# A change to a kernel

A Trainium2 kernel in Tile for eight cores. Each change is traced through the code before it is run; then its result is given, and at the end why.

## The reference

~~~python
import math
import jax, jax.numpy as jnp
from jax import lax
import numpy as np
D_MODEL = 2048
BATCH = 1
SEQ = 256
DEPTH = 1
DIFF_HEADS = 8
DIFF_HEAD_DIM = 64
DIFF_V_DIM = 2 * DIFF_HEAD_DIM
DIFF_WIDTH = DIFF_HEADS * DIFF_V_DIM
SWA_Q_HEADS = 16
SWA_KV_HEADS = 4
SWA_GROUP = SWA_Q_HEADS // SWA_KV_HEADS
SWA_HEAD_DIM = 64
SWA_WIDTH = SWA_Q_HEADS * SWA_HEAD_DIM
SWA_KV_WIDTH = SWA_KV_HEADS * SWA_HEAD_DIM
WINDOW = 128
Q_BLOCK = 128
D_FF = 5504
NORM_EPS = 1e-6
N_BRANCHES = 2
NEG_INF = -1e30
COL_SIZES = (DIFF_WIDTH, DIFF_WIDTH, DIFF_WIDTH, SWA_WIDTH, SWA_KV_WIDTH, SWA_KV_WIDTH, N_BRANCHES * D_MODEL)
IN_COLS = DIFF_WIDTH * 3 + SWA_WIDTH + 2 * SWA_KV_WIDTH + N_BRANCHES * D_MODEL
kernel_name = "hybrid_diffattn_swa_sink_gated_macaron"
def rmsnorm(x, g):
    xf = x.astype(jnp.float32)
    y = xf * lax.rsqrt(jnp.mean(xf * xf, axis=-1, keepdims=True) + NORM_EPS)
    return (y * g.astype(jnp.float32)).astype(x.dtype)
def alibi_slopes(n):
    return jnp.asarray(2.0 ** (-8.0 * np.arange(1, n + 1) / n), dtype=jnp.float32)
def swiglu(h, w_in, w_out):
    gu = h @ w_in
    g, u = jnp.split(gu, 2, axis=-1)
    return (jax.nn.silu(g) * u) @ w_out
def diff_attention(q, k, v, lam_params, subln, lam_init):
    B, S = q.shape[0], q.shape[1]
    nb = S // Q_BLOCK
    scale = DIFF_HEAD_DIM ** -0.5
    q = q.reshape(B, S, DIFF_HEADS, 2, DIFF_HEAD_DIM) * scale
    k = k.reshape(B, S, DIFF_HEADS, 2, DIFF_HEAD_DIM)
    v = v.reshape(B, S, DIFF_HEADS, DIFF_V_DIM)
    lp = lam_params.astype(jnp.float32)
    lam = jnp.exp(jnp.sum(lp[0] * lp[1])) - jnp.exp(jnp.sum(lp[2] * lp[3])) + lam_init
    slopes = alibi_slopes(DIFF_HEADS)
    k_pos = jnp.arange(S, dtype=jnp.int32)
    qb = jnp.moveaxis(q.reshape(B, nb, Q_BLOCK, DIFF_HEADS, 2, DIFF_HEAD_DIM), 1, 0)
    def body(args):
        qi, i = args
        s = jnp.einsum('bqhcd,bkhcd->bhcqk', qi, k).astype(jnp.float32)
        q_pos = i * Q_BLOCK + jnp.arange(Q_BLOCK, dtype=jnp.int32)
        dist_i = q_pos[:, None] - k_pos[None, :]
        dist = dist_i.astype(jnp.float32)
        bias = -slopes[:, None, None, None] * dist
        s = jnp.where(dist_i >= 0, s + bias, NEG_INF)
        p = jax.nn.softmax(s, axis=-1)
        a = p[:, :, 0] - lam * p[:, :, 1]
        return jnp.einsum('bhqk,bkhe->bqhe', a.astype(v.dtype), v)
    o = lax.map(body, (qb, jnp.arange(nb, dtype=jnp.int32)))
    o = jnp.moveaxis(o, 0, 1).reshape(B, S, DIFF_HEADS, DIFF_V_DIM)
    o = rmsnorm(o, subln) * (1.0 - lam_init)
    return o.reshape(B, S, DIFF_WIDTH)
def swa_attention(q, k, v, sinks):
    B, S = q.shape[0], q.shape[1]
    nb = S // Q_BLOCK
    scale = SWA_HEAD_DIM ** -0.5
    qb = (q * scale).reshape(B, nb, Q_BLOCK, SWA_KV_HEADS, SWA_GROUP, SWA_HEAD_DIM)
    kb = k.reshape(B, nb, Q_BLOCK, SWA_KV_HEADS, SWA_HEAD_DIM)
    vb = v.reshape(B, nb, Q_BLOCK, SWA_KV_HEADS, SWA_HEAD_DIM)
    pad = ((0, 0), (1, 0), (0, 0), (0, 0), (0, 0))
    kk = jnp.concatenate([jnp.pad(kb, pad)[:, :-1], kb], axis=2)
    vv = jnp.concatenate([jnp.pad(vb, pad)[:, :-1], vb], axis=2)
    s = jnp.einsum('bnqkgd,bnskd->bnkgqs', qb, kk).astype(jnp.float32)
    blk = jnp.arange(nb, dtype=jnp.int32)[:, None]
    q_pos = blk * Q_BLOCK + jnp.arange(Q_BLOCK, dtype=jnp.int32)[None, :]
    k_pos = blk * Q_BLOCK - Q_BLOCK + jnp.arange(2 * Q_BLOCK, dtype=jnp.int32)[None, :]
    dist_i = q_pos[:, :, None] - k_pos[:, None, :]
    mask = (dist_i >= 0) & (dist_i < WINDOW) & (k_pos[:, None, :] >= 0)
    slopes = alibi_slopes(SWA_Q_HEADS).reshape(SWA_KV_HEADS, SWA_GROUP)
    bias = -slopes[None, :, :, None, None] * dist_i.astype(jnp.float32)[:, None, None]
    s = jnp.where(mask[None, :, None, None], s + bias[None], NEG_INF)
    sink = jnp.broadcast_to(sinks.astype(jnp.float32).reshape(1, 1, SWA_KV_HEADS, SWA_GROUP, 1, 1),
                            s.shape[:-1] + (1,))
    p = jax.nn.softmax(jnp.concatenate([s, sink], axis=-1), axis=-1)[..., :-1]
    o = jnp.einsum('bnkgqs,bnskd->bnqkgd', p.astype(vv.dtype), vv)
    return o.reshape(B, S, SWA_WIDTH)
def setup_float32(seed: int = 0) -> dict:
    key = jax.random.key(0)
    ks = jax.random.split(key, 20)
    f32 = jnp.float32
    def w(k, shape, fan_in):
        return jax.random.normal(k, shape, f32) * (fan_in ** -0.5)
    def gain(k, dim):
        return 1.0 + 0.02 * jax.random.normal(k, (DEPTH, dim), f32)
    return {
        "x": jax.random.normal(ks[0], (BATCH, SEQ, D_MODEL), f32),
        "ffn1_norm_pre": gain(ks[1], D_MODEL),
        "ffn1_w_in": w(ks[2], (DEPTH, D_MODEL, 2 * D_FF), D_MODEL),
        "ffn1_w_out": w(ks[3], (DEPTH, D_FF, D_MODEL), D_FF),
        "ffn1_norm_post": gain(ks[4], D_MODEL),
        "mix_norm_pre": gain(ks[5], D_MODEL),
        "w_in": w(ks[6], (DEPTH, D_MODEL, IN_COLS), D_MODEL),
        "diff_lambda": 0.1 * jax.random.normal(ks[7], (DEPTH, 4, DIFF_HEAD_DIM), f32),
        "diff_subln": gain(ks[8], DIFF_V_DIM),
        "swa_sinks": 0.5 * jax.random.normal(ks[9], (DEPTH, SWA_Q_HEADS), f32),
        "w_branch_diff": w(ks[10], (DEPTH, DIFF_WIDTH, D_MODEL), DIFF_WIDTH),
        "w_branch_swa": w(ks[11], (DEPTH, SWA_WIDTH, D_MODEL), SWA_WIDTH),
        "w_out": w(ks[12], (DEPTH, D_MODEL, D_MODEL), D_MODEL),
        "mix_norm_post": gain(ks[13], D_MODEL),
        "ffn2_norm_pre": gain(ks[14], D_MODEL),
        "ffn2_w_in": w(ks[15], (DEPTH, D_MODEL, 2 * D_FF), D_MODEL),
        "ffn2_w_out": w(ks[16], (DEPTH, D_FF, D_MODEL), D_FF),
        "ffn2_norm_post": gain(ks[17], D_MODEL),
    }
def reference_float32(x, ffn1_norm_pre, ffn1_w_in, ffn1_w_out, ffn1_norm_post, mix_norm_pre, w_in,
              diff_lambda, diff_subln, swa_sinks, w_branch_diff, w_branch_swa, w_out,
              mix_norm_post, ffn2_norm_pre, ffn2_w_in, ffn2_w_out, ffn2_norm_post):
    split_idx = []
    acc = 0
    for c in COL_SIZES[:-1]:
        acc += c
        split_idx.append(acc)
    for l in range(DEPTH):
        lam_init = 0.8 - 0.6 * math.exp(-0.3 * l)
        h = rmsnorm(x, ffn1_norm_pre[l])
        x = x + 0.5 * rmsnorm(swiglu(h, ffn1_w_in[l], ffn1_w_out[l]), ffn1_norm_post[l])
        h = rmsnorm(x, mix_norm_pre[l])
        proj = h @ w_in[l]
        dq, dk, dv, sq, sk, sv, gates = jnp.split(proj, split_idx, axis=-1)
        B, S = x.shape[0], x.shape[1]
        sk = sk.reshape(B, S, SWA_KV_HEADS, SWA_HEAD_DIM)
        sv = sv.reshape(B, S, SWA_KV_HEADS, SWA_HEAD_DIM)
        ya = diff_attention(dq, dk, dv, diff_lambda[l], diff_subln[l], lam_init) @ w_branch_diff[l]
        yb = swa_attention(sq, sk, sv, swa_sinks[l]) @ w_branch_swa[l]
        ga, gb = jnp.split(gates, 2, axis=-1)
        y = (jax.nn.sigmoid(ga) * ya + jax.nn.sigmoid(gb) * yb) @ w_out[l]
        x = x + rmsnorm(y, mix_norm_post[l])
        h = rmsnorm(x, ffn2_norm_pre[l])
        x = x + 0.5 * rmsnorm(swiglu(h, ffn2_w_in[l], ffn2_w_out[l]), ffn2_norm_post[l])
    return x
_drawn_inputs = setup_float32
def setup_float32(seed=0):
    import zlib
    import numpy as np
    out = dict(_drawn_inputs(seed))
    spreads = {}
    factors = {'ffn1_norm_pre': 3.036,
     'ffn1_norm_post': 4.606,
     'diff_subln': 11.218,
     'swa_sinks': 17.708,
     'mix_norm_post': 10.917,
     'ffn2_norm_pre': 18.579,
     'ffn2_norm_post': 117.278}
    for name, (base, spread) in spreads.items():
        noise = np.random.default_rng([zlib.crc32(name.encode()), seed]).standard_normal(out[name].shape)
        drawn = base * np.exp(spread * noise) if base else spread * noise
        out[name] = __import__('jax').numpy.asarray(drawn.astype(out[name].dtype))
    for name, factor in factors.items():
        out[name] = (out[name] * factor).astype(out[name].dtype)
    return out
def setup_inputs():
    return {k: jnp.asarray(v).astype(jnp.bfloat16) for k, v in setup_float32(0).items()}
def reference(**inputs):
    out = reference_float32(**{k: v.astype(jnp.float32) for k, v in inputs.items()})
    return jax.tree.map(lambda v: v.astype(jnp.bfloat16), out)
~~~

## The kernel

This version passes the check below. Parts that the changes do not touch are left out, as marked.

~~~python
import math
import numpy as np
import concourse.bass as bass
from concourse import mybir
BF = mybir.dt.bfloat16
F32 = mybir.dt.float32
ACT = mybir.ActivationFunctionType
OP = mybir.AluOpType
AX = mybir.AxisListType
ET = mybir.EngineType
P = 128
NKT = 16
def pos(k):
    return (k % 2) * 8 + k // 2
DFF = 688
NJ = 6
EPS = 1e-6
ALL8 = ("core_a", "core_b", "hbm")
def input_shard_spec():
    return {
        "ffn1_w_out": (None, ALL8, None),
        "ffn2_w_out": (None, ALL8, None),
        "w_branch_diff": (None, None, ALL8),
        "w_branch_swa": (None, None, ALL8),
        "w_out": (None, ALL8, None),
        "swa_sinks": (None, ALL8),
    }
# ... lines 28 to 41 left out
def _consts_bf():
    import ml_dtypes
    c = np.zeros((P, 400), np.float32)
    c[:, 0:128] = np.eye(P)
    c[:, 128:256] = 1.0
    for p in range(P):
        c[p, 256 + p % 16] = 1.0
    e = np.zeros((P, 8, P), np.float32)
    for c_ in range(8):
        for p in range(P):
            e[p, c_, c_ * 16 + p % 16] = 1.0
    return np.concatenate([c[:, :272], e.reshape(P, 1024)], 1).astype(ml_dtypes.bfloat16)
def _own_sel():
    import ml_dtypes
    c = np.zeros((8, P, 16), np.float32)
    for r in range(8):
        for t in range(16):
            c[r, 16 * r + t, t] = 1.0
    return c.reshape(8 * P, 16).astype(ml_dtypes.bfloat16)
def kernel(tc, ins, outs):
    nc = tc.nc
    pid = nc.partition_id()
    out = outs[0]
    bias_d = nc.inline_tensor(_bias_table(), name="bias_tab")
# ... lines 66 to 74 left out
    ):
        def pa(dtype=F32):
            return ps.tile([P, 512 if dtype == F32 else 1024], dtype, tag="a", bufs=6, name="pa")
        def po(dtype=F32):
            return ps.tile([P, 512 if dtype == F32 else 1024], dtype, tag="o", bufs=2, name="po")
        loads = []
        def ld(out, in_, depth=None):
            d = nc.sync.dma_start(out=out, in_=in_)
            if depth is not None and len(loads) >= depth:
                tc.add_manual_dep(d.ins, loads[-depth].ins.name,
                                  mybir.DependencyInfo(mybir.DependencyClass.Sync, mybir.DependencyReason.DATA),
                                  reason="bounded load queue")
            loads.append(d)
        cbf = per.tile([P, 1296], BF, name="cbf")
        graw = per.tile([80, 128], BF, name="graw")
        xr = [per.tile([P, 2048], BF, name=f"xr{h}") for h in range(2)]
        W1 = [per.tile([P, 2, DFF], BF, name=f"w1_{k}") for k in range(NKT)]
        WR = per.tile([P, NKT, 2, 64], BF, name="wr")
        W2 = [per.tile([P, 2048], BF, name=f"w2_{j}") for j in range(NJ)]
        bias = per.tile([P, 3, 256], F32, name="bias")
        own = per.tile([P, 16], BF, name="own")
        subln = per.tile([P, 128], BF, name="subln")
        lamr = per.tile([P, 256], BF, name="lamr")
        snk = per.tile([P, 2], BF, name="snk")
        WM = [per.tile([P, 4, 1152], BF, name=f"wm{g}") for g in range(4)]
        WO = per.tile([P, 2, 2048], BF, name="wo")
        gains = per.tile([P, 96], F32, name="gains")
        gperm = per.tile([P, 96], F32, name="gperm")
        gpp = per.tile([P, 2, 16], F32, name="gpp")
        gfin = per.tile([P, 256], BF, name="gfin")
        XT = [per.tile([P, NKT, P], BF, name=f"xt{h}") for h in range(2)]
        RB = [per.tile([P, P], F32, name=f"rb{h}") for h in range(2)]
        RR0 = [per.tile([P, 1], F32, name=f"rr{h}") for h in range(2)]
        XRES = [per.tile([P, NKT, 16], F32, name=f"xres{h}") for h in range(2)]
        identf = per.tile([P, P], F32, name="identf")
        onesf = per.tile([P, P], F32, name="onesf")
        modf = per.tile([P, P], F32, name="modf")
        cst = per.tile([P, 4], F32, name="cst")
        KT = per.tile([P, 2, 2, P], BF, name="kt_all")
        QZ = [per.tile([P, 4, P], BF, name=f"qz{h}") for h in range(2)]
        VV = per.tile([P, 2, 192], BF, name="vv")
        GT = [per.tile([P, 4, P], F32, name=f"gt{h}") for h in range(2)]
        RCV = [per.tile([P, 2048], BF, name=f"rcv{h}") for h in range(2)]
        HB = [per.tile([P, 2048], BF, name=f"hb{h}") for h in range(2)]
        OBT = [per.tile([P, 2048], BF, name=f"ob{h}") for h in range(2)]
        RBX = [[per.tile([P, P], F32, name=f"rbx{s}{h}") for h in range(2)] for s in range(2)]
        OB = [t[:].rearrange("p (r f) -> p r f", r=8) for t in OBT]
        FB = HB
        YP = xr
        WB = [XT[i][:].rearrange("p k t -> p (k t)").rearrange("p (r c) -> p r c", r=8) for i in range(2)]
# ... lines 125 to 128 left out
        def warm(n):
            o = po()
            for _ in range(n):
                nc.tensor.matmul(o[:], wz[:, 0:P], wz, start=True, stop=True)
        nc.scalar.dma_start(out=graw[0:16, :], in_=ins["ffn1_norm_pre"][0, :].rearrange("(k d) -> k d", k=16))
        ld(cbf[:, 0:272], cbf_d[:, 0:272])
        for q in range(2):
            ld(xr[0][:, q * 1024:(q + 1) * 1024], x[0, 0:128, q * 1024:(q + 1) * 1024])
        for i, n in enumerate(["ffn1_norm_post", "mix_norm_pre", "mix_norm_post", "ffn2_norm_pre"]):
            nc.scalar.dma_start(out=graw[16 * i + 16:16 * i + 32, :], in_=ins[n][0, :].rearrange("(k d) -> k d", k=16))
        nc.scalar.preload_act_table_set("natural_log_exp_and_others")
        HT = [per.tile([P, NJ, P], BF, name=f"ht{h}") for h in range(2)]
# ... lines 141 to 144 left out
        for h in range(2):
            nc.gpsimd.memset(QZ[h][:].rearrange("p a t -> p (a t)"), 0.0)
        def load_w1(name, depth, mid=None):
            src = ins[name][0].rearrange("k (g c) -> k g c", g=2)
            for k in range(NKT):
                if depth is None:
                    ld(W1[k][:], src[k * P:(k + 1) * P, :, bass.ds(pid * DFF, DFF)])
                else:
                    for g in range(2):
                        ld(W1[k][:, g, :], src[k * P:(k + 1) * P, g, bass.ds(pid * DFF, DFF)], depth)
                if mid and k in mid:
                    mid[k]()
        def pack_rem(k):
            nc.gpsimd.tensor_copy(WR[:, k, :, 0:48], W1[k][:, :, 640:DFF])
        def load_w2(name, depth):
            w = 1024 if depth is None else 512
            for q in range(2048 // w):
                for j in range(NJ):
                    n = min(P, DFF - j * P)
                    cs = slice(q * w, q * w + w)
                    ld(W2[j][:n, cs], ins[name][0, j * P:j * P + n, cs], depth)
        def load_x1():
            ld(xr[1][:], x[0, 128:256, :])
            ld(own[:], own_d[bass.ds(pid * P, P), :])
        load_w1("ffn1_w_in", None, {1: load_x1})
        load_w2("ffn1_w_out", None)
        wi = ins["w_in"][0]
        half = pid // 2
        D, DG, DB = 4, 4, 5
        def load_qkv():
            for g in range(4):
                if g == 2:
                    ld(lamr[:], ins["diff_lambda"].rearrange("o a d -> o (a d)").broadcast_to([P, 256]))
                    ld(snk[:], ins["swa_sinks"][0:1, :].broadcast_to([P, 2]))
                    ld(subln[:], ins["diff_subln"][0:1, :].broadcast_to([P, 128]))
                rows = wi[g * 512:(g + 1) * 512, :].rearrange("(k p) c -> p k c", p=P)
                for k in range(4):
                    ld(WM[g][:, k, 0:512].rearrange("p (s c) -> p s c", s=4),
                       rows[:, k, 0:4096].rearrange("p (s c) -> p s c", s=4)[:, :, bass.ds(pid * 128, 128)], D)
                for s in range(2):
                    ld(WM[g][:, :, 512 + 64 * s:576 + 64 * s], rows[:, :, bass.ds(half * 64 + (4096 + 256 * s), 64)], D)
        def load_gates():
            for s in range(2):
                for g in range(4):
                    rows = wi[g * 512:(g + 1) * 512, :].rearrange("(k p) c -> p k c", p=P)
                    ld(WM[g][:, :, 640 + 256 * s:896 + 256 * s],
                       rows[:, :, bass.ds(pid * 256 + (4608 + 2048 * s), 256)], DG)
        def load_small():
            ld(bias[:].rearrange("p a b -> p (a b)"), bias_d[bass.ds(pid * P, P), :], D)
        def load_branch():
            for i, n in enumerate(["w_branch_diff", "w_branch_swa"]):
                for q in range(4):
                    ld(WB[i][:, 2 * q:2 * q + 2, :], ins[n][0, 256 * q:256 * q + 256, :].rearrange("(k p) c -> p k c", p=P), DB)
            for q in range(4):
                for j in range(2):
                    ld(WO[:, j, q * 512:(q + 1) * 512], ins["w_out"][0, j * P:(j + 1) * P, q * 512:(q + 1) * 512], DB)
        def load_late_small():
            ld(cbf[:, 272:1296], cbf_d[:, 272:1296], D)
            for c in range(8):
                ld(gfin[16 * c:16 * c + 16, :], ins["ffn2_norm_post"][0:1, 256 * c:256 * c + 256].broadcast_to([16, 256]), D)
        load_qkv()
        load_small()
        load_gates()
        GN = {n: i for i, n in enumerate(["pre1", "post1", "prem", "postm", "pre2"])}
        G1 = gains[:, 0:16]
        def gq(n):
            return gperm[:, 16 * GN[n]:16 * GN[n] + 16]
        for i, v in enumerate([EPS, math.log(0.5), math.log(0.8)]):
            nc.vector.memset(cst[:, i:i + 1], v)
        LB = {1.0: 0.0, 0.5: cst[:, 1:2], 0.8: cst[:, 2:3]}
        def rpow(dst, src, n, post):
            nc.scalar.activation(dst, src, ACT.Ln, bias=cst[:, 0:1], scale=1.0 / n)
            nc.scalar.activation(dst, dst, ACT.Exp, bias=LB[post], scale=-0.5)
        def sigm(dst, src):
            nc.vector.tensor_scalar(src, src, -43.0, None, OP.max)
            nc.scalar.activation(dst, src, ACT.Exp, scale=-1.0)
            nc.scalar.activation(dst, dst, ACT.Ln, bias=1.0)
            nc.scalar.activation(dst, dst, ACT.Exp, scale=-1.0)
# ... lines 223 to 226 left out
        def gains_rest():
            gp = po(BF)
            nc.tensor.transpose(gp[:, 0:80], graw[:], ident[0:80, 0:80])
            nc.vector.tensor_copy(gains[:, 16:80], gp[:, 16:80])
            nc.vector.tensor_copy(gperm[:, 0:80].rearrange("p (n j c) -> p n j c", n=5, j=2), gains[:, 0:80].rearrange("p (n c j) -> p n j c", n=5, j=2))
            nc.vector.tensor_tensor(gpp[:, 0, :], gq("post1"), gq("prem"), OP.mult)
            nc.vector.tensor_tensor(gpp[:, 1, :], gq("postm"), gq("pre2"), OP.mult)
        def stage0_t(h):
            for q in range(2):
                tp = po(BF)
                for k in range(8):
                    kk = q * 8 + k
                    nc.tensor.transpose(tp[:, k * P:(k + 1) * P], xr[h][:, kk * P:(kk + 1) * P], ident)
                for q2 in range(2):
                    ks = slice(q * 8 + q2 * 4, q * 8 + q2 * 4 + 4)
                    nc.vector.tensor_tensor(
                        XT[h][:, ks, :], tp[:, q2 * 512:(q2 + 1) * 512].rearrange("p (k t) -> p k t", k=4),
                        G1[:, ks].unsqueeze(2).broadcast_to([P, 4, P]), OP.mult)
        def stage0_ss(h):
            ss = wk.tile([P, 1], F32, name="ss0")
            nc.scalar.activation(WO[:, h, :], xr[h][:], ACT.Square, accum_out=ss[:])
            rpow(RR0[h][:], ss[:], 2048, 1.0)
            return ss
        def stage0_s(h):
            dg = wk.tile([P, P], F32, bufs=1, name="dg")
            nc.vector.tensor_scalar(dg[:], identf[:], RR0[h][:], None, OP.mult)
            rp = po()
            nc.tensor.matmul(rp[:, 0:128], onesf[:], dg[:], start=True, stop=True)
            nc.scalar.copy(RB[h][:], rp[:, 0:128])
            op_ = po()
            for k in range(NKT):
                nc.tensor.matmul(op_[:, pos(k) * 16:(pos(k) + 1) * 16], xr[h][:, k * P:(k + 1) * P], own[:], start=True, stop=True)
            nc.scalar.copy(XRES[h][:].rearrange("p k t -> p (k t)"), op_[:, 0:256])
        class FfnIn:
            def __init__(self, h, xsrc):
                self.x = xsrc
                self.hT = HT[h]
                self.b = [pa() for _ in range(3)]
            def k(self, k):
                for t in range(10):
                    nc.tensor.matmul(
                        self.b[t // 4][:, (t % 4) * P:(t % 4 + 1) * P], W1[k][:, t % 2, (t // 2) * P:(t // 2 + 1) * P], self.x(k),
                        start=(k == 0 and t % 4 == 0), stop=(k == NKT - 1), skip_group_check=True)
            def rem(self):
                for k in range(NKT):
                    nc.tensor.matmul(self.b[2][:, 2 * P:3 * P], WR[:, k].rearrange("p g c -> p (g c)"), self.x(k),
                                     start=False, stop=(k == NKT - 1), skip_group_check=True)
            def silu(self, rb):
# ... lines 275 to 282 left out
                def fin(i, g1, th):
                    gg, uu, hh, n, c = parts[i]
                    nc.vector.tensor_tensor(th[:n], th[:n], g1[:n], OP.mult)
                    nc.vector.tensor_tensor(hh, uu, th[:n], OP.mult)
                prev = None
                gs = wk.tile([P, 4, P], F32, tag="k2a", bufs=1, name="gs")
                ts = wk.tile([P, 4, P], F32, tag="k2b", bufs=1, name="ts")
                for i, (gg, uu, hh, n, c) in enumerate(parts):
                    if i < 2:
                        g1, th = gs[:, 2 * i:2 * i + 2, :], ts[:, 2 * i:2 * i + 2, :]
                    else:
                        g1 = wk.tile([P, c, P], F32, tag=f"g1{i}", bufs=1, name="g1")
                        th = wk.tile([P, c, P], F32, tag=f"th{i}", bufs=1, name="th")
                    nc.vector.tensor_tensor(g1[:n], gg, rb[:n, :].unsqueeze(1).broadcast_to([n, c, P]), OP.mult)
                    sigm(th[:n], g1[:n])
                    if prev:
                        fin(*prev)
                    prev = (i, g1, th)
                    yield
                fin(*prev)
                yield
        with tc.collective(replica_groups=G8, shared_outs=[t[:] for t in [*RCV, *HB, *OBT, *RBX[0], *RBX[1]]], sems=26) as cc:
            sems = list(cc.sems)
            def send(dst, src, **kw):
                s = sems.pop(0)
                inc = cc.remote_dma_broadcast_einops(dst, src, remote_sem=s, **kw)
                cc.wait_inc(s, inc, acquire=[dst])
            def project(h, lhs, rhs, nk, rr, alloc):
                yp = YP[h]
                sc = rr if rr is not None else 1.0
                for c in range(8):
                    cs = slice(c * 256, c * 256 + 256)
                    o = alloc()
                    for j in range(nk):
                        nc.tensor.matmul(o[:, 0:256], lhs(j), rhs(j)[:, cs], start=(j == 0), stop=(j == nk - 1))
                        if j < nk - 1:
                            yield
                    if c % 2 == 0:
                        nc.vector.tensor_scalar(yp[:, cs], o[:, 0:256], sc, None, OP.mult)
                    else:
                        nc.scalar.mul(yp[:, cs], o[:, 0:256], sc)
                    if c in (3, 7):
                        hs = slice((c - 3) * 256, (c + 1) * 256)
                        send(RCV[h][:, hs], yp[:, hs], rearrange="R (S p) f -> S (R p) f")
                    yield
            def ffn_out(h, hT, rr):
                return project(h, lambda j: hT[:, j, :], lambda j: W2[j][:, :], NJ, rr, pa)
            def colsum(src):
                sq = wk.tile([P, 256], BF, tag="sq", name="sq")
                nc.scalar.activation(sq[:], src, ACT.Square)
                return sq
            def colsum_mm(sq):
                sp = po()
                for k in range(NKT):
                    nc.tensor.matmul(sp[:, 0:16], ones, sq[:, k * 16:(k + 1) * 16], start=(k == 0), stop=(k == NKT - 1))
                return sp
            def b16(v):
                return v.unsqueeze(1).broadcast_to([P, NKT, 16])
            def bk(v):
                return v.unsqueeze(2).broadcast_to([P, NKT, 16])
            RRX = {}
            def chain(s, h, post, pre, scale):
                rcv = RCV[h]
                xgp = wk.tile([P, NKT, 16], F32, tag="xgp", name="xgp")
                nc.gpsimd.tensor_tensor(xgp[:], XRES[h][:], bk(gq(pre)), OP.mult)
                q3 = wk.tile([P, NKT, 3, 16], BF, tag="q3", bufs=1, name="q3")
                nc.gpsimd.tensor_tensor(q3[:, :, 2, :], XRES[h][:], XRES[h][:], OP.mult)
                yield
                yt = po()
                for k in range(NKT):
# ... lines 353 to 355 left out
                yg = wk.tile([P, NKT, 16], F32, tag="yg", bufs=1, name="yg")
                nc.vector.tensor_tensor(yg[:], y3, bk(gpp[:, s, :]), OP.mult)
                yx = wk.tile([P, NKT, 16], F32, tag="yx", bufs=1, name="yx")
                nc.vector.tensor_tensor(yx[:], y3, bk(gq(post)), OP.mult)
                nc.scalar.activation(q3[:, :, 1, :], yx[:], ACT.Square)
                nc.vector.tensor_tensor(q3[:, :, 0, :], yx[:], XRES[h][:], OP.mult)
                yield
                sp = colsum_mm(sq)
                r = wk.tile([P, 16], F32, tag="r", name="r")
                rpow(r[:], sp[:, 0:16], 2048, scale)
                nc.vector.tensor_tensor(yg[:], yg[:], b16(r[:]), OP.mult)
                hn = wk.tile([P, NKT, 16], BF, tag="hn", name="hn")
                nc.vector.tensor_tensor(hn[:], yg[:], xgp[:], OP.add)
                send(HB[h][:].rearrange("p (r f) -> p r f", r=8), hn[:].rearrange("p k t -> p (k t)"), repeat="R p f -> S p R f")
                yield
                s3 = po()
                for k in range(NKT):
                    nc.tensor.matmul(s3[:, 0:48], ones, q3[:, k].rearrange("p a t -> p (a t)"), start=(k == 0), stop=(k == NKT - 1))
                u = wk.tile([P, 16], F32, tag="u", name="u")
# ... lines 375 to 379 left out
                r2 = wk.tile([P, 16], F32, tag="r2", name="r2")
# ... lines 381 to 383 left out
                nc.gpsimd.tensor_tensor(XRES[h][:], yx[:], XRES[h][:], OP.add)
                yield
                rp = po()
                nc.tensor.matmul(rp[:, 0:1], RBX[s][h][0:1, :], onesf[0:1, 0:1], start=True, stop=True)
                rr = wk.tile([P, 2], F32, tag=f"rrx{s}", name="rr")
                nc.scalar.copy(rr[:, 0:1], rp[:, 0:1])
                nc.scalar.mul(rr[:, 1:2], rp[:, 0:1], 0.125)
                RRX[s, h] = rr
                yield
            def final_res(h):
                xt = pa()
                for j in range(2):
                    nc.tensor.transpose(xt[:, j * P:(j + 1) * P], XRES[h][:, j * 8:(j + 1) * 8, :].rearrange("p k t -> p (k t)"), identf[:])
                xf = wk.tile([P, NKT, 16], F32, tag="xgp", name="xf")
                nc.scalar.copy(xf[:].rearrange("p k t -> p (k t)"), xt[:, 0:256])
                return xf
            def final_norm(h, xf):
                rcv = RCV[h]
                yt = pa()
                for c in range(8):
                    nc.tensor.matmul(yt[:, 0:256], selc[:, c, :], rcv[:, c * 256:(c + 1) * 256], start=(c == 0), stop=(c == 7))
                jq = wk.tile([P, 256], BF, tag="sq", name="jq")
                sf = wk.tile([P, 1], F32, tag="sf", name="sf")
                RRX["sq", h] = nc.scalar.activation(jq[:], yt[:, 0:256], ACT.Square, accum_out=sf[:])
                yg = wk.tile([P, 256], F32, tag="yg", bufs=1, name="ygf")
                nc.vector.tensor_tensor(yg[:], yt[:, 0:256], gfin[:], OP.mult)
                yield
                sp = pa()
                nc.tensor.matmul(sp[:, 0:1], modf[:], sf[:], start=True, stop=True)
                r = wk.tile([P, 1], F32, tag="rf", name="rf")
                rpow(r[:], sp[:, 0:1], 2048, 0.5)
                xff = xf[:].rearrange("p k t -> p (k t)")
                xo = wk.tile([P, 256], BF, tag="xo", name="xo")
                nc.vector.scalar_tensor_tensor(xo[:], yg[:], r[:], xff, OP.mult, OP.add)
                for q in range(2):
                    send(FB[h][:, q * 1024:(q + 1) * 1024], xo[64 * q:64 * q + 64, :], repeat="R (c t) f -> S (R t) (c f)", sizes={"c": 4})
                    if h == 1:
                        store(1, q)
                yield
            def store(h, q, after=None):
                cs = slice(q * 1024, q * 1024 + 1024)
                d = nc.sync.dma_start(out=out[0, h * P:(h + 1) * P, cs], in_=FB[h][:, cs])
                if after is not None:
                    tc.add_manual_dep(d.ins, after.ins.name,
                                      mybir.DependencyInfo(mybir.DependencyClass.Sync, mybir.DependencyReason.DATA),
                                      reason="store behind the last exchange")
            def hsrc(h):
                return lambda k: HB[h][:].rearrange("p (r f) -> p r f", r=8)[:, :, pos(k) * 16:(pos(k) + 1) * 16]
            def wm(k):
                return WM[k // 4][:, k % 4, :]
            def mix_unit(o, col, h):
                hs = hsrc(h)
                for k in range(NKT):
                    nc.tensor.matmul(o, wm(k)[:, col:col + P], hs(k), start=(k == 0), stop=(k == NKT - 1))
                    if k == 7:
                        yield
            QV = {}
            def qkv(h):
                for br, (ck, cq) in enumerate(((128, 0), (512, 384))):
                    qk = pa()
                    QV[h, br] = qk
                    yield from mix_unit(qk[:, 0:P], ck, h)
                    yield
                    yield from mix_unit(qk[:, P:2 * P], cq, h)
                    nc.scalar.copy(QZ[h][0:64, 2 * br, :], qk[0:64, P:2 * P])
                    nc.scalar.copy(QZ[h][64:128, 2 * br + 1, :], qk[64:128, P:2 * P])
                    if br == 1:
                        vt = wk.tile([P, 2, P], BF, tag="vt", name="vt")
                        QV[h, 3] = vt
                        nc.scalar.copy(vt[64:128, 1, :], qk[64:128, 0:P])
                    yield
                v = pa()
                yield from mix_unit(v[:, 0:P], 256, h)
                nc.scalar.copy(vt[:, 0, :], v[:, 0:128])
                yield
            def qkv_k(h):
                hs = hsrc(h)
                q0, q1, v = pa(), pa(), pa()
                QV[h, 0], QV[h, 1] = q0, q1
                cols = [(q0, 0, 128), (q0, P, 0), (q1, 0, 512), (q1, P, 384), (v, 0, 256)]
                for k in range(NKT):
                    for t, o, c in cols:
                        nc.tensor.matmul(t[:, o:o + P], wm(k)[:, c:c + P], hs(k), start=(k == 0 and o == 0), stop=(k == NKT - 1), skip_group_check=True)
                    if k < NKT - 1:
                        yield
                vt = wk.tile([P, 2, P], BF, tag="vt", name="vt")
                QV[h, 3] = vt
                nc.scalar.copy(QZ[h][0:64, 0, :], q0[0:64, P:2 * P])
                nc.scalar.copy(QZ[h][64:128, 1, :], q0[64:128, P:2 * P])
                nc.scalar.copy(QZ[h][0:64, 2, :], q1[0:64, P:2 * P])
                nc.scalar.copy(QZ[h][64:128, 3, :], q1[64:128, P:2 * P])
                nc.scalar.copy(vt[64:128, 1, :], q1[64:128, 0:P])
                nc.scalar.copy(vt[:, 0, :], v[:, 0:128])
                yield
            def k_evac(h, br):
                qk = QV[h, br]
                rb = RBX[0][h]
                if br == 0:
                    nc.vector.tensor_tensor(KT[:, 0, h, :], qk[:, 0:P], rb[:], OP.mult)
                else:
                    nc.vector.tensor_tensor(KT[0:64, 1, h, :], qk[0:64, 0:P], rb[0:64, :], OP.mult)
                    nc.vector.tensor_tensor(KT[64:128, 1, h, :], qk[0:64, 0:P], rb[0:64, :], OP.mult)
            def v_tr(h):
                vt = QV[h, 3]
                vp = po(BF)
                nc.tensor.transpose(vp[:, 0:P], vt[:, 0, :], ident)
                nc.tensor.transpose(vp[:, P:P + 64], vt[64:128, 1, :], ident[64:128, 64:128])
                nc.scalar.mul(VV[:, h, :], vp[:, 0:192], RRX[0, h][:, 0:1])
            GP = {}
            def gates(h):
                for q in range(2):
                    g = pa()
                    GP[h, q] = g
                    for i in range(2):
                        yield from mix_unit(g[:, i * P:(i + 1) * P], 640 + (2 * q + i) * P, h)
                        yield
            def g_evac(h, q):
                rbb = RBX[0][h][:].unsqueeze(1).broadcast_to([P, 2, P])
                gt = GT[h][:, 2 * q:2 * q + 2, :]
                nc.vector.tensor_tensor(gt, GP[h, q][:, 0:2 * P].rearrange("p (a t) -> p a t", a=2), rbb, OP.mult)
                sigm(gt, gt)
            def attention(h):
                W = P * (h + 1)
                nb = h + 1
                bs = slice(256 - W, 256)
                pp = wk.tile([P, 4, 256], BF, tag="k2a", bufs=1, name="pp")
                den = wk.tile([P, 4], F32, tag="den", name="den")
                nm = wk.tile([P, 4], F32, tag="nm", name="nm")
                for br in range(2):
                    s = pa()
                    s3 = s[:, 0:2 * W].rearrange("p (c k) -> p c k", c=2)
                    kk = KT[:, br, 0:nb, :].rearrange("p b t -> p (b t)")
                    for c in range(2):
                        nc.tensor.matmul(s3[:, c, :], QZ[h][:, 2 * br + c, :], kk, start=True, stop=True)
                    sb = wk.tile([P, 2, 256], F32, tag="sb", name="sb")
                    bb = bias[:, 0:1, bs].broadcast_to([P, 2, W]) if br == 0 else bias[:, 1:3, bs]
                    nc.vector.scalar_tensor_tensor(sb[:, :, 0:W], s3, RRX[0, h][:, 1:2], bb, OP.mult, OP.add)
                    nmb = nm[:, 2 * br:2 * br + 2]
                    nc.vector.tensor_reduce(nmb, sb[:, :, 0:W], axis=AX.X, op=OP.max, negate=True)
                    if br == 1:
                        nc.vector.tensor_tensor(nmb, nmb, nsnk[:], OP.min)
                        es = wk.tile([P, 2], F32, tag="es", name="es")
                        nc.vector.tensor_tensor(es[:], snkf[:], nm[:, 2:4], OP.add)
                    for c in range(2):
                        i = 2 * br + c
                        nc.scalar.activation(pp[:, i, 0:W], sb[:, c, 0:W], ACT.Exp, bias=nm[:, i:i + 1], accum_out=den[:, i:i + 1])
                    if br == 1:
                        nc.scalar.activation(es[:], es[:], ACT.Exp)
                    yield
                tp = [None, None]
                aT = wk.tile([P, 8, P], BF, tag="k2b", bufs=1, name="aT")
                n = 2 * nb * P
                for br in range(2):
                    tp = pa(BF)
                    for c in range(2):
                        for b in range(nb):
                            o = (c * nb + b) * P
                            nc.tensor.transpose(tp[:, o:o + P], pp[:, 2 * br + c, b * P:(b + 1) * P], ident)
                    dst = aT[:, 2 * br * nb:2 * (br + 1) * nb, :].rearrange("p a t -> p (a t)")
                    if br == 0:
                        nc.vector.tensor_copy(dst, tp[:, 0:n])
                    else:
                        nc.scalar.copy(dst, tp[:, 0:n])
                    yield
                nc.vector.tensor_tensor(den[:, 2:4], den[:, 2:4], es[:], OP.add)
                rec = wk.tile([P, 4], F32, tag="rec", name="rec")
# ... lines 550 to 552 left out
                for c in range(4):
                    lo, hi, vs = ((0, 128, slice(0, 128)), (128, 256, slice(0, 128)), (256, 320, slice(128, 192)), (320, 384, slice(128, 192)))[c]
                    for b in range(nb):
                        nc.tensor.matmul(o[:, lo:hi], aT[:, c * nb + b, :], VV[:, b, vs], start=(b == 0), stop=(b == nb - 1))
                t1 = wk.tile([P, P], F32, tag="t1", bufs=1, name="t1")
                nc.scalar.mul(t1[:], o[:, 128:256], rec[:, 1:2])
                od = wk.tile([P, P], F32, tag="od", bufs=1, name="od")
                nc.vector.scalar_tensor_tensor(od[:], o[:, 0:128], rec[:, 0:1], t1[:], OP.mult, OP.add)
                jk = wk.tile([P, P], F32, tag="jk", bufs=1, name="jk")
                so = wk.tile([P, 1], F32, tag="so", name="so")
                nc.scalar.activation(jk[:], od[:], ACT.Square, accum_out=so[:])
                ro = wk.tile([P, 1], F32, tag="ro", name="ro")
                rpow(ro[:], so[:], 128, 0.8)
                on = wk.tile([P, 256], BF, tag="on", name="on")
                for c in range(2):
                    nc.vector.tensor_scalar(on[:, 128 + 64 * c:192 + 64 * c], o[:, 256 + 64 * c:320 + 64 * c], rec[:, 2 + c:3 + c], None, OP.mult)
                nc.vector.scalar_tensor_tensor(on[:, 0:128], od[:], ro[:], subln[:], OP.mult, OP.mult)
                yield
                tq = po(BF)
                for c in range(2):
                    nc.tensor.transpose(tq[:, c * P:(c + 1) * P], on[:, c * P:(c + 1) * P], ident)
                oT = wk.tile([P, 256], BF, tag="oT", name="oT")
                nc.vector.tensor_copy(oT[:], tq[:, 0:256])
                send(OB[h], oT[:], repeat="R p f -> S p R f")
                yield
            ZT = {}
            def branch(h, alloc):
                b = alloc()
                for br in range(2):
                    for m in range(2):
                        i = 2 * br + m
                        for r in range(8):
                            nc.tensor.matmul(b[:, i * P:(i + 1) * P], WB[br][:, r, m * P:(m + 1) * P],
                                             OB[h][:, r, br * P:(br + 1) * P], start=(r == 0), stop=(r == 7))
                zz = wk.tile([P, 2, 256], F32, tag="sb", name="zz")
                nc.vector.tensor_tensor(zz[:].rearrange("p a t -> p (a t)"), b[:], GT[h][:].rearrange("p a t -> p (a t)"), OP.mult)
                zT = wk.tile([P, 2, P], BF, tag="zT", name="zT")
                nc.vector.tensor_tensor(zT[:].rearrange("p a t -> p (a t)"), zz[:, 0, :], zz[:, 1, :], OP.add)
                ZT[h] = zT
            def w_out(h, alloc):
                return project(h, lambda j: ZT[h][:, j, :], lambda j: WO[:, j, :], 2, None, alloc)
            def drain(g):
                for _ in g:
                    pass
            def adv(g, n=1):
                for _ in range(n):
                    next(g)
# ... lines 600 to 602 left out
            stage0_ss(0)
            fa = FfnIn(0, lambda k: XT[0][:, k, :])
            fb = FfnIn(1, lambda k: XT[1][:, k, :])
            for k in range(NKT):
                pack_rem(k)
            for k in range(10):
                fa.k(k)
                if k == 1:
                    stage0_t(1)
# ... lines 612 to 618 left out
                if k >= 2:
                    fb.k(k - 2)
            for k in range(10, NKT):
                fa.k(k)
            fa.rem()
            drain(fa.silu(RB[0]))
            for k in range(8, NKT):
                fb.k(k)
            fb.rem()
            load_branch()
            load_w1("ffn2_w_in", DB)
            oA = ffn_out(0, fa.hT, RR0[0][:])
            sB = fb.silu(RB[1])
            adv(sB, 2)
            adv(oA, 12)
# ... lines 634 to 636 left out
            adv(oA, 24)
            cA = chain(0, 0, "post1", "prem", 0.5)
            next(cA)
            lamf = per.tile([P, 2, 64], F32, name="lamf")
            lv = lamr[:].rearrange("p (a b d) -> p a b d", a=2, b=2)
            lam2 = per.tile([P, 2], F32, name="lam2")
            lame = per.tile([P, 2], F32, name="lame")
            nlam = per.tile([P, 1], F32, name="nlam")
            snkf = per.tile([P, 2], F32, name="snkf")
            nsnk = per.tile([P, 2], F32, name="nsnk")
            def small_consts():
                nc.vector.tensor_tensor(lamf[:], lv[:, :, 0, :], lv[:, :, 1, :], OP.mult)
                nc.vector.tensor_reduce(lam2[:], lamf[:], axis=AX.X, op=OP.add)
                nc.scalar.activation(lame[:], lam2[:], ACT.Exp)
                nc.vector.scalar_tensor_tensor(nlam[:], lame[:, 1:2], -0.2, lame[:, 0:1], OP.add, OP.subtract)
                nc.vector.tensor_copy(snkf[:], snk[:])
                nc.vector.tensor_scalar(nsnk[:], snk[:], -1.0, None, OP.mult)
                nc.vector.tensor_copy(modf[:].rearrange("p (c t) -> p c t", c=8), sel.unsqueeze(1).broadcast_to([P, 8, 16]))
            def run(seq):
                for w in seq.split():
                    n, _, c = w.partition("*")
                    for _ in range(int(c or 1)):
                        st = STEP[n]
                        if callable(st):
                            st()
                        else:
                            next(st)
            oB = ffn_out(1, fb.hT, RR0[1][:])
            cB = chain(0, 1, "post1", "prem", 0.5)
            cA1 = chain(1, 0, "postm", "pre2", 1.0)
            cB1 = chain(1, 1, "postm", "pre2", 1.0)
            def tail_loads():
                load_w2("ffn2_w_out", DB)
                load_late_small()
            F = {}
            def fstep(h):
                if h not in F:
                    F[h] = [FfnIn(h, hsrc(h)), 0]
                f = F[h]
                f[0].k(f[1])
                if h == 0:
                    pack_rem(f[1])
                f[1] += 1
            STEP = dict(
                oB=oB, cA=cA, cB=cB, cA1=cA1, cB1=cB1, W2=tail_loads, consts=small_consts,
                qA=qkv_k(0), qB=qkv(1), aA=attention(0), aB=attention(1), gA=gates(0), gB=gates(1),
                kA0=lambda: k_evac(0, 0), kA1=lambda: k_evac(0, 1), kB0=lambda: k_evac(1, 0), kB1=lambda: k_evac(1, 1),
                vA=lambda: v_tr(0), vB=lambda: v_tr(1),
                eA0=lambda: g_evac(0, 0), eA1=lambda: g_evac(0, 1), eB0=lambda: g_evac(1, 0), eB1=lambda: g_evac(1, 1),
                brA=lambda: branch(0, pa), brB=lambda: branch(1, po),
                wA=w_out(0, pa), wB=w_out(1, po),
                fa=lambda: fstep(0), fb=lambda: fstep(1),
            )
            run("""
                oB*17 cA oB*5 cA oB*3 cA oB*23 W2 cB
                qA*6 consts qA*4 cB qA*2 cB qA*2 cB qA*2 cA
                kA0 kA1 aA aA qB*4 aA vA aA kB0 cB gA aA aB gA*3 aA qB*4 kB1 aB eA0 qB*2
                gA*2 aB vB gA*2 aB eA1 brA aB gB*2
                wA*16 aB gB*4 cA1 cA1 eB0 cA1 gB*2 cA1 eB1
                brB fa*2 wB*4 fa wB*4 fa wB*4 fa wB*4 cB1
                fa*3 cA1 fa cB1 fa cB1 fa*4 cB1 fb*2 fa*2 cB1
            """)
            fa, fb, nb = F[0][0], F[1][0], F[1][1]
            fa.rem()
            drain(fa.silu(RBX[1][0]))
            for k in range(nb, NKT):
                fb.k(k)
            fb.rem()
            oA = ffn_out(0, fa.hT, RRX[1, 0][:, 0:1])
            sB = fb.silu(RBX[1][1])
            adv(sB, 2)
            adv(oA, 12)
            adv(sB, 1)
            adv(oA, 12)
            adv(sB, 2)
            drain(oA)
            xf0 = final_res(0)
            xf1 = final_res(1)
            oB = ffn_out(1, fb.hT, RRX[1, 1][:, 0:1])
            nA = final_norm(0, xf0)
            nB = final_norm(1, xf1)
            adv(oB, 20)
            next(nA)
# ... lines 720 to 727 left out
~~~

## The check

Each version is built for the chip and then run in the instruction-level simulator with its race detector on. The run must end, and the outputs must be finite and agree with the reference within bounds. A version can fail by a data race, a semaphore race, a deadlock, NaN or inf, wrong values, a read of memory that it has not written, or a refusal by the build. The simulator fills memory that was never written with NaN and refuses most reads of bytes that still belong to an earlier tile. Tile gives a tile its slot at its first write; tiles of one tag take their slots in the order in which the code first writes them, while other ready work may be reordered; a deadlock over slots is found when the kernel is built.

## Change 1, to the kernel above

~~~diff
--- before.py
+++ after.py
@@ -170,7 +170,7 @@
         load_w2("ffn1_w_out", None)
         wi = ins["w_in"][0]
         half = pid // 2
-        D, DG, DB = 4, 4, 5
+        D, DG, DB = 6, 6, 5
         def load_qkv():
             for g in range(4):
                 if g == 2:
@@ -179,16 +179,18 @@
                     ld(subln[:], ins["diff_subln"][0:1, :].broadcast_to([P, 128]))
                 rows = wi[g * 512:(g + 1) * 512, :].rearrange("(k p) c -> p k c", p=P)
                 for k in range(4):
-                    ld(WM[g][:, k, 0:512].rearrange("p (s c) -> p s c", s=4),
-                       rows[:, k, 0:4096].rearrange("p (s c) -> p s c", s=4)[:, :, bass.ds(pid * 128, 128)], D)
+                    for s in range(2):
+                        ld(WM[g][:, k, 256 * s:256 * s + 256].rearrange("p (s c) -> p s c", s=2),
+                           rows[:, k, 2048 * s:2048 * s + 2048].rearrange("p (s c) -> p s c", s=2)[:, :, bass.ds(pid * 128, 128)], D)
                 for s in range(2):
                     ld(WM[g][:, :, 512 + 64 * s:576 + 64 * s], rows[:, :, bass.ds(half * 64 + (4096 + 256 * s), 64)], D)
         def load_gates():
             for s in range(2):
                 for g in range(4):
                     rows = wi[g * 512:(g + 1) * 512, :].rearrange("(k p) c -> p k c", p=P)
-                    ld(WM[g][:, :, 640 + 256 * s:896 + 256 * s],
-                       rows[:, :, bass.ds(pid * 256 + (4608 + 2048 * s), 256)], DG)
+                    for k in range(0, 4, 2):
+                        ld(WM[g][:, k:k + 2, 640 + 256 * s:896 + 256 * s],
+                           rows[:, k:k + 2, bass.ds(pid * 256 + (4608 + 2048 * s), 256)], DG)
         def load_small():
             ld(bias[:].rearrange("p a b -> p (a b)"), bias_d[bass.ds(pid * P, P), :], D)
         def load_branch():
@@ -438,29 +440,11 @@
                     if k == 7:
                         yield
             QV = {}
-            def qkv(h):
-                for br, (ck, cq) in enumerate(((128, 0), (512, 384))):
-                    qk = pa()
-                    QV[h, br] = qk
-                    yield from mix_unit(qk[:, 0:P], ck, h)
-                    yield
-                    yield from mix_unit(qk[:, P:2 * P], cq, h)
-                    nc.scalar.copy(QZ[h][0:64, 2 * br, :], qk[0:64, P:2 * P])
-                    nc.scalar.copy(QZ[h][64:128, 2 * br + 1, :], qk[64:128, P:2 * P])
-                    if br == 1:
-                        vt = wk.tile([P, 2, P], BF, tag="vt", name="vt")
-                        QV[h, 3] = vt
-                        nc.scalar.copy(vt[64:128, 1, :], qk[64:128, 0:P])
-                    yield
-                v = pa()
-                yield from mix_unit(v[:, 0:P], 256, h)
-                nc.scalar.copy(vt[:, 0, :], v[:, 0:128])
-                yield
             def qkv_k(h):
                 hs = hsrc(h)
-                q0, q1, v = pa(), pa(), pa()
-                QV[h, 0], QV[h, 1] = q0, q1
-                cols = [(q0, 0, 128), (q0, P, 0), (q1, 0, 512), (q1, P, 384), (v, 0, 256)]
+                kk, qq, v = pa(), pa(), pa()
+                QV[h] = kk
+                cols = [(kk, 0, 128), (qq, 0, 0), (kk, P, 512), (qq, P, 384), (v, 0, 256)]
                 for k in range(NKT):
                     for t, o, c in cols:
                         nc.tensor.matmul(t[:, o:o + P], wm(k)[:, c:c + P], hs(k), start=(k == 0 and o == 0), stop=(k == NKT - 1), skip_group_check=True)
@@ -468,21 +452,18 @@
                         yield
                 vt = wk.tile([P, 2, P], BF, tag="vt", name="vt")
                 QV[h, 3] = vt
-                nc.scalar.copy(QZ[h][0:64, 0, :], q0[0:64, P:2 * P])
-                nc.scalar.copy(QZ[h][64:128, 1, :], q0[64:128, P:2 * P])
-                nc.scalar.copy(QZ[h][0:64, 2, :], q1[0:64, P:2 * P])
-                nc.scalar.copy(QZ[h][64:128, 3, :], q1[64:128, P:2 * P])
-                nc.scalar.copy(vt[64:128, 1, :], q1[64:128, 0:P])
+                for c in range(4):
+                    ps_ = slice(64 * (c % 2), 64 * (c % 2) + 64)
+                    nc.scalar.copy(QZ[h][ps_, c, :], qq[ps_, (c // 2) * P:(c // 2 + 1) * P])
                 nc.scalar.copy(vt[:, 0, :], v[:, 0:128])
                 yield
-            def k_evac(h, br):
-                qk = QV[h, br]
+            def k_evac(h):
+                kk = QV[h]
                 rb = RBX[0][h]
-                if br == 0:
-                    nc.vector.tensor_tensor(KT[:, 0, h, :], qk[:, 0:P], rb[:], OP.mult)
-                else:
-                    nc.vector.tensor_tensor(KT[0:64, 1, h, :], qk[0:64, 0:P], rb[0:64, :], OP.mult)
-                    nc.vector.tensor_tensor(KT[64:128, 1, h, :], qk[0:64, 0:P], rb[0:64, :], OP.mult)
+                nc.vector.tensor_tensor(KT[:, 0, h, :], kk[:, 0:P], rb[:], OP.mult)
+                nc.vector.tensor_tensor(KT[0:64, 1, h, :], kk[0:64, P:2 * P], rb[0:64, :], OP.mult)
+                nc.vector.tensor_tensor(KT[64:128, 1, h, :], kk[0:64, P:2 * P], rb[0:64, :], OP.mult)
+                nc.vector.tensor_copy(QV[h, 3][64:128, 1, :], kk[64:128, P:2 * P])
             def v_tr(h):
                 vt = QV[h, 3]
                 vp = po(BF)
@@ -679,8 +660,8 @@
                 f[1] += 1
             STEP = dict(
                 oB=oB, cA=cA, cB=cB, cA1=cA1, cB1=cB1, W2=tail_loads, consts=small_consts,
-                qA=qkv_k(0), qB=qkv(1), aA=attention(0), aB=attention(1), gA=gates(0), gB=gates(1),
-                kA0=lambda: k_evac(0, 0), kA1=lambda: k_evac(0, 1), kB0=lambda: k_evac(1, 0), kB1=lambda: k_evac(1, 1),
+                qA=qkv_k(0), qB=qkv_k(1), aA=attention(0), aB=attention(1), gA=gates(0), gB=gates(1),
+                kA=lambda: k_evac(0), kB=lambda: k_evac(1),
                 vA=lambda: v_tr(0), vB=lambda: v_tr(1),
                 eA0=lambda: g_evac(0, 0), eA1=lambda: g_evac(0, 1), eB0=lambda: g_evac(1, 0), eB1=lambda: g_evac(1, 1),
                 brA=lambda: branch(0, pa), brB=lambda: branch(1, po),
@@ -689,12 +670,12 @@
             )
             run("""
                 oB*17 cA oB*5 cA oB*3 cA oB*23 W2 cB
-                qA*6 consts qA*4 cB qA*2 cB qA*2 cB qA*2 cA
-                kA0 kA1 aA aA qB*4 aA vA aA kB0 cB gA aA aB gA*3 aA qB*4 kB1 aB eA0 qB*2
-                gA*2 aB vB gA*2 aB eA1 brA aB gB*2
-                wA*16 aB gB*4 cA1 cA1 eB0 cA1 gB*2 cA1 eB1
-                brB fa*2 wB*4 fa wB*4 fa wB*4 fa wB*4 cB1
-                fa*3 cA1 fa cB1 fa cB1 fa*4 cB1 fb*2 fa*2 cB1
+                qA*6 consts qA*4 cB qA*2 cB qA*4 cA
+                kA aA aA qB cB qB*4 aA vA qB aA qB*3 aA qB*5 aA qB*2 cB
+                kB aB aB gA*4 aB vB gA*2 aB eA0 gA*2 eA1 brA gB
+                wA*16 aB gB*3 aB cA1 gB*2 cA1 gB*2 cA1 eB0 eB1
+                brB cA1 wB*8 fa wB*4 fa wB*4 cB1
+                fa*3 cA1 fa*4 cB1 fa cB1 fa*4 cB1 fb*2 fa*2 cB1
             """)
             fa, fb, nb = F[0][0], F[1][0], F[1][1]
             fa.rem()
~~~

### Trace

1. Hunks in order.
   - `D, DG, DB = 6, 6, 5`: depth of the bounded load queue, for `load_qkv`, `load_small`, `load_gates` and `load_late_small`.
   - `load_qkv`: each four-segment load of `WM[g][:, k, 0:512]` becomes two two-segment loads.
   - `load_gates`: each load over four k rows becomes two over two rows.
   - `qkv` is removed. `qkv_k` regroups its three PSUM tiles (tag "a", 6 slots) as `kk`, `qq`, `v`; `QV[h]` now holds `kk`.
   - The QZ copies become a loop, and the small V copy into `vt[64:128, 1, :]` moves to `k_evac`, on VectorE.
   - `k_evac(h)` does both branches.
   - `STEP`: `qB=qkv_k(1)`, and `kA`, `kB` replace four names.
   - The `run` string is reordered.

2. Queue depth. `ld` adds a dependency on `loads[-depth]`, always an earlier load, so depth 6 points backwards. Do the loads under `D` and `DG` wait on later compute? `WM`, `bias`, `lamr`, `snk` and `subln` are fresh `per` tiles; the `load_late_small` loads follow `load_w2(..., DB)`, whose W2 overwrites wait for `ffn_out` reads already in the code. No cycle results.

3. Split loads. For s=0 the source is `rows[:, k, 0:2048]` as two segments of 1024, sliced at pid*128: the dq and dk columns, into WM columns 0:128 and 128:256. For s=1 the source is 2048:4096: dv and sq, into 256:384 and 384:512. The old form used four segments of 1024 with the same placement. Gates: k=0 writes rows 0:2 and k=2 rows 2:4 of each 256-column slice, so all four rows are covered. Every WM byte read later still has a writer.

4. Accumulation in `qkv_k`. Two groups share the bank of `kk`, at columns 0:128 and 128:256; likewise `qq`. Can one clear the other? At k=0 the order is (kk,0) start, (qq,0) start, (kk,128) no start, (qq,128) no start, (v,0) start. The Trainium skill's PSUM page states that a `first_mm` clears the whole bank's bits, and a later matmul without it overwrites where the bit is clear. Only the first matmul in each bank has start, so (kk,128) at k=0 overwrites and k=1..15 accumulate. The columns are disjoint. The matmuls run in program order on TensorE, per the TensorE page, so (kk,0) clears before (kk,128) writes.

5. Column meaning. `kk` 0:128 is WM column 128 (dk); `kk` 128:256 is WM 512:640, swa k in partitions 0:64 and swa v in 64:128. `qq` 0:128 is dq and 128:256 is sq. In the loop, c=0 takes partitions 0:64 of qq 0:128; c=1 takes 64:128 of the same; c=2 and c=3 take 128:256. These match the old QZ slots 0..3. The zero halves still come from the memset of QZ.

6. `k_evac`. Each `tensor_tensor` has one PSUM input (`kk`) and one SBUF input (`rb`), within the one-PSUM-input limit of VectorE. `KT[64:128, 1, h]` takes `kk[0:64, P:2P]`, the same duplication of swa k as before. `tensor_copy(QV[h, 3][64:128, 1, :], kk[64:128, P:2 * P])` reads fp32 PSUM and writes bf16 SBUF, which is allowed. Is `vt` complete before `v_tr`? `kA` precedes `vA` and `kB` precedes `vB` in the string; `v_tr` reads `vt[:, 0, :]` (written at the end of `qkv_k`) and `vt[64:128, 1, :]` only. The never-written `vt[0:64, 1, :]` is not read. The key `QV[h]` does not clash with `QV[h, 3]`.

7. Generator counts, since a surplus `next` would raise and a shortage would omit work.
   - `qkv_k` has 15 + 1 yields = 16. qA: 6+4+2+4 = 16. qB: 1+4+1+3+5+2 = 16.
   - `chain`, printed yields: 5. cA: one `next(cA)`, three in line 1, one in line 2. cB: 1, 2, then one after the first qB and one before kB = 5. cA1: 3 in the wA line, 1 after brB, 1 after `fa*3` = 5. cB1: 1+4 = 5.
   - `attention`, printed yields: 2+2+1+1 = 6. aA: 2+1+1+1+1. aB: 2+1+1+1+1.
   - `gates` 8: gA 4+2+2; gB 1+3+2+2. `w_out` 16: wA 16; wB 8+4+4.
   - fa: 1+1+3+4+1+4+2 = 16; fb 2.
   Parts of `chain` and `attention` are left out, but their step totals equal those of the old string.

8. Does any step read before its source? qB starts after cB's third step, which sends `HB[1]`. cB's fourth step completes `s3`, and its fifth sets `RRX[0, 1]` from `RBX[0][1]`; kB, aB and vB come after the fifth. The send of `RBX` itself is in left-out lines, but lies before the fifth step, which reads it. cA's fifth precedes kA. aB starts after kB and after qB's last step, so `KT[:, :, 1]` and `QZ[1]` are written. vA precedes aA's fifth step, where VV is used; vB precedes aB's fifth. eA0 comes after gA 6 and eA1 after gA 8; eB0 and eB1 after gB 8; brB after both and after aB 6. fa starts after cA1's third step, and fb after cB1's fourth.

9. PSUM slots of tag "a". qA holds 3 until step 16 frees `qq` and `v`, and kA frees `kk`. aA's two score tiles are evacuated in their own steps. From the first qB, 3 are live while aA steps 3 and 4 take one transient each: 4. Even if the output tile `o`, whose allocation is left out, uses this tag, it is 4 as well. After kB none of qB's remain. GP takes 2, plus one for an aB transpose or brA: 3. gB's 2 plus a wA tile: 3. They are released by eB0 and eB1 before fa's 3, then fb's 3 make 6. Can a waiting first write block the work that frees a slot? aA step 3 comes after qB's tiles, and those wait for `HB[1]`, sent before and not dependent on aA. No cycle appears.

10. Tags with one or two buffers. `q3` and `yx` live from chain steps 1 and 2 to step 4. cA reaches step 4 before cB step 1; cB step 4 precedes cA1 step 1; cA1 step 4 is `brB cA1`, ahead of the first cB1. `pp` (k2a) and `aT` (k2b) of aA are last read in its steps 4 and 5, and aB starts after aA's sixth. `vt` of half 0 is last read by vA, before qB 16 first writes the second. `wB` runs in even counts, so no project tile remains open across the interleaved fa or cB1 steps.

11. Remote overwrites. `HB[0]` is sent again in cA1 step 3. Can a remote core still read the old bytes through gA? The sender's `RCV[0]` must contain every core's wA product, which depends on `ZT[0]`, on brA, and on eA0/eA1, which consume that core's gA matmuls. `HB[1]` follows the same path through wB, brB, eB0/eB1 and gB, with qB's reads earlier on the same in-order TensorE queue. Each send pops its own semaphore in the same order on all cores, and the number of sends is unchanged.

12. Weighing. No fault was found in bytes, counts, slots or ordering. The riskiest new access is the VectorE write of `vt[64:128, 1, :]` moved out of `qkv_k`; it is closed by `kA` and `kB` standing before `vA` and `vB`, with `kk` held until then. The remaining doubt lies in the left-out chain and attention lines. A pass is expected.

Verdict before the run: it passes the check (chance of passing: 90 in 100).

### Result

The version passed the check.

## Why change 1 passed

A near version gave wrong values:

~~~text
AssertionError: relative error 2.659748e-01 > 2e-2
assert 0.265974767729981 < 0.02
~~~

From that version to this one:

~~~diff
--- before.py
+++ after.py
@@ -171,5 +171,5 @@
         wi = ins["w_in"][0]
         half = pid // 2
-        D, DG, DB = 4, 3, 5
+        D, DG, DB = 6, 6, 5
         def load_qkv():
             for g in range(4):
@@ -180,6 +180,7 @@
                 rows = wi[g * 512:(g + 1) * 512, :].rearrange("(k p) c -> p k c", p=P)
                 for k in range(4):
-                    ld(WM[g][:, k, 0:512].rearrange("p (s c) -> p s c", s=4),
-                       rows[:, k, 0:4096].rearrange("p (s c) -> p s c", s=4)[:, :, bass.ds(pid * 128, 128)], D)
+                    for s in range(2):
+                        ld(WM[g][:, k, 256 * s:256 * s + 256].rearrange("p (s c) -> p s c", s=2),
+                           rows[:, k, 2048 * s:2048 * s + 2048].rearrange("p (s c) -> p s c", s=2)[:, :, bass.ds(pid * 128, 128)], D)
                 for s in range(2):
                     ld(WM[g][:, :, 512 + 64 * s:576 + 64 * s], rows[:, :, bass.ds(half * 64 + (4096 + 256 * s), 64)], D)
@@ -188,6 +189,7 @@
                 for g in range(4):
                     rows = wi[g * 512:(g + 1) * 512, :].rearrange("(k p) c -> p k c", p=P)
-                    ld(WM[g][:, :, 640 + 256 * s:896 + 256 * s],
-                       rows[:, :, bass.ds(pid * 256 + (4608 + 2048 * s), 256)], DG)
+                    for k in range(0, 4, 2):
+                        ld(WM[g][:, k:k + 2, 640 + 256 * s:896 + 256 * s],
+                           rows[:, k:k + 2, bass.ds(pid * 256 + (4608 + 2048 * s), 256)], DG)
         def load_small():
             ld(bias[:].rearrange("p a b -> p (a b)"), bias_d[bass.ds(pid * P, P), :], D)
@@ -674,5 +676,5 @@
                 wA*16 aB gB*3 aB cA1 gB*2 cA1 gB*2 cA1 eB0 eB1
                 brB cA1 wB*8 fa wB*4 fa wB*4 cB1
-                fa*3 cA1 fa*3 cB1 fa cB1 fa*4 cB1 fb*2 fa*2 cB1
+                fa*3 cA1 fa*4 cB1 fa cB1 fa*4 cB1 fb*2 fa*2 cB1
             """)
             fa, fb, nb = F[0][0], F[1][0], F[1][1]
~~~

Most easily broken was the hand-counted schedule. The rule is in the code: `fstep` issues one `f[0].k(f[1])` and, for half 0, one `pack_rem(f[1])` per `fa` token, and after `run` only `fa.rem()` follows, with no catch-up loop. So the string must hold exactly 16 `fa` tokens (`NKT = 16`). It does: 1 and 1 in the `brB` line, then 3+4+1+4+2 from `fa*3 cA1 fa*4 cB1 fa cB1 fa*4 cB1 fb*2 fa*2 cB1`. The unchanged kernel had 5+11. Half 1's own `fb.k` steps are protected otherwise, by `for k in range(nb, NKT)`, but its `fb.rem()` reads the same `WR`, which only the `fa` tokens repack for the second feed-forward.

The near version had `fa*3` where this one has `fa*4` after `cA1`: 15 tokens. `k(15)` never ran for half 0, so the second feed-forward's ten gate and up blocks lacked the last of 16 contraction slices. `pack_rem(15)` was skipped too, leaving the first feed-forward's columns in `WR[:, 15]`, which both `fa.rem()` and `fb.rem()` multiplied. Those bytes were written, so the result stayed finite, and `skip_group_check=True` was set on the groups. That gives `relative error 2.659748e-01 > 2e-2`. The message names no tile; the other differing lines change queue depth and split loads over the same bytes, so they are unlikely causes.

On a chip. No chip run of this version is shown, and a pass in the simulator leaves that open.

The trace in hindsight. The forecast was right. Step 7 decided it: "fa: 1+1+3+4+1+4+2 = 16" recounts correctly, and it said a shortage "would omit work", which is what the near version did. Its chain and attention totals rest partly on left-out lines.

Step 9 overcounts twice in issue order. "GP takes 2, plus one for an aB transpose or brA: 3": 3 holds for the transpose, but `eA0` and `eA1` precede `brA`, so 1. "gB's 2 plus a wA tile: 3": only one `gB` precedes `wA*16`, so 2. Both stay under 6.

Step 12 called the moved `vt` write riskiest; the token count was the place a near version broke. The pass settles the slot doubt of step 9 for the build.

To carry over. When a change rewrites a hand-written schedule string, recount every token against its generator's or counter's full length, first for callable steps such as `fa`, where a missing token raises nothing and has no catch-up loop.
